# A change to a kernel

A Trainium2 kernel in raw Bass. Each change is traced through the code before it is run; then its result is given, and at the end why.

## The inputs

From the reference program:

~~~python
D_MODEL = 1024
BATCH = 1
SEQ = 256
DEPTH = 2
DEC_BATCH = 8
DEC_SEQ = 1
PAST_LEN = 2048
PAGE_SIZE = 128
D_MIX = D_MODEL
D_CONV = D_MIX // 2
D_LRU = D_MIX - D_CONV
N_LRU_HEADS = 8
LRU_HEAD_DIM = D_LRU // N_LRU_HEADS
SHORT_CONV_W = 3
LRU_CONV_W = 4
LRU_C = 8.0
D_IN = 3 * D_CONV + 2 * D_LRU
N_MEM = 256
N_MEM_HEADS = 4
MEM_HEAD_DIM = D_MODEL // N_MEM_HEADS
D_FF = 2816
N_EXPERTS = 8
TOP_K = 2
D_FF_EXPERT = 1408
N_DENSE = (DEPTH + 1) // 2
N_MOE = DEPTH // 2
EPS = 1e-6
kernel_name = 'hybrid_shortconv_rglru_xattn_moe_step'
~~~

The reference program's inputs, by name, type and shape:

~~~text
x_prompt: float32 [1, 256, 1024]
x_sample: float32 [8, 1, 1024]
state_shortconv: float32 [2, 8, 2, 512]
state_lru_conv: float32 [2, 8, 3, 512]
state_lru_h: float32 [2, 8, 512]
cache_mem_k: float32 [2, 8, 256, 4, 256]
cache_mem_v: float32 [2, 8, 256, 4, 256]
mem_prompt: float32 [1, 256, 1024]
norm_mix: float32 [2, 1024]
w_in: float32 [2, 1024, 2560]
w_short_conv: float32 [2, 3, 512]
w_lru_conv: float32 [2, 4, 512]
b_lru_conv: float32 [2, 512]
w_lru_a: float32 [2, 8, 64, 64]
b_lru_a: float32 [2, 512]
w_lru_x: float32 [2, 8, 64, 64]
b_lru_x: float32 [2, 512]
lru_lambda: float32 [2, 512]
norm_conv_out: float32 [2, 512]
norm_lru_out: float32 [2, 512]
w_mix_out: float32 [2, 1024, 1024]
norm_xattn: float32 [2, 1024]
norm_mem: float32 [2, 1024]
w_q: float32 [2, 1024, 1024]
w_k: float32 [2, 1024, 1024]
w_v: float32 [2, 1024, 1024]
w_o: float32 [2, 1024, 1024]
norm_ffn: float32 [2, 1024]
w_ff_gate: float32 [1, 1024, 2816]
w_ff_up: float32 [1, 1024, 2816]
w_ff_down: float32 [1, 2816, 1024]
w_router: float32 [1, 1024, 8]
w_moe_gate: float32 [1, 8, 1024, 1408]
w_moe_up: float32 [1, 8, 1024, 1408]
w_moe_down: float32 [1, 8, 1408, 1024]
norm_final: float32 [1024]
~~~

## The kernel

This version passes the check below. Parts that the changes do not touch are left out, as marked.

~~~python
import concourse.bass as bass
from concourse import mybir
from contextlib import ExitStack
import numpy as np
D = 1024
KT = D // 128
SEQ, DEC = 256, 8
T = SEQ + DEC
DEPTH = 2
G = 4
NZ = 20
MEM = 256
# ... lines 13 to 15 left out
E, FE = 8, 1408
FET = FE // 128
EPS = 1e-6
AREA = 20392
RAWS = 4
CW = 3072
DNW = 2816
DW = 2048
# ... lines 24 to 29 stand in the diff
SEL = 128 + 2 * 8 + 2
K_OF = ((0, 1, 2, 3), (1, 2, 3))
IN_AT, V_AT, K_AT, MIX_AT, Q_AT, O_AT = (0, 61), (10, 71), (14, 75), (18, 78), (22, 82), (26, 86)
K_NEXT, GU0, DOWN0, DOWN_END, MOE0 = 30, 31, 53, 61, 90
def places(l):
# ... lines 35 to 40 left out
UPW, DNQ = FE // 4, D // 4
# ... lines 42 to 50 left out
def moe_width(u):
    return moe_rows(u)[1] * (D if moe_phase(u)[0] == "down" else FE)
# ... lines 53 to 60 left out
_w = dict(g_mix=8, g_x=8, g_mem=8, g_ffn=8, g_fin=8, w_sc=12, w_lc=16, b_lc=4, b_a=4, b_x=4, lam=4,
          g_co=4, g_lo=4, st_sc=64, st_lc=96, st_h=32)
PK = {}
# ... lines 64 to 70 left out
def build(nc, x_in, mem_in, pk_in, dense_in, gu_in, down_in, moe_in, lru_in, router_in, cache_in,
# ... lines 72 to 76 left out
    with ctx:
        def sb(name, shape, dt=f32):
            return ctx.enter_context(nc.sbuf_tensor(name, shape, dt))
        def sem(name):
            return ctx.enter_context(nc.semaphore(name))
        raw = sb("raw", [128, RAWS, CW])
        whi = [sb(f"whi{i}", [128, HW], f32r) for i in range(4)]
        whi_at = nc.sbuf_base - 16 * HW
        wlo = [sb(f"wlo{i}", [128, HW], f32r) for i in range(4)]
        wlo_at = nc.sbuf_base - 16 * HW
        wcache = [nc.alloc_sbuf_tensor_at(f"wcache{i}{j}", [128, DW], f32, offset=o + 4 * DW * i)
                  for i in range(3) for j, o in enumerate((whi_at, wlo_at))]
        wide = [nc.alloc_sbuf_tensor_at(f"wide{i}", [128, CW], f32, offset=o + 4 * CW * i)
                for i in range(2) for o in (whi_at, wlo_at)]
        x = sb("x", [128, KT, T])
        a_hi = sb("a_hi", [128, KT, T], f32r)
        a_lo = sb("a_lo", [128, KT, T], f32r)
        pk = sb("pk", [128, DEPTH, NPK])
# ... lines 95 to 100 stand in the diff
        spt = sb("spt", [128, 4, DEPTH, G])
        rt = sb("rt", [128, T])
        rstd = sb("rstd", [128, T])
        stat = sb("stat", [128, 64])
        rcol = sb("rcol", [128, 4])
        area = sb("area", [128, AREA])
        probe = nc.sbuf_base
        base = probe - AREA * 4
        def at(name, offset, shape, dt=f32):
# ... lines 110 to 120 left out
        kts = [at(f"kt{i}", o, [128, KT, MEM]) for i, o in enumerate((24576, 16384))]
        vt = at("vt", 32768, [128, MT, D])
        z = at("z", 40960, [128, NZ, T])
        sq = at("sq", 40960, [128, KT, T])
        xc, rg, ig, av = (at(nm, 62080 + 4224 * i, [128, G, T]) for i, nm in enumerate(("xc", "rg", "ig", "av")))
        th = at("th", 40960, [128, G, T])
        hs = at("hs", 45184, [128, G, T])
        hf = at("hf", 71040, [128, KT, T])
# ... lines 129 to 136 left out
        o_s = at("o_s", 75008, [128, D])
# ... lines 138 to 145 left out
        ht = at("ht", 0, [128, 2, 2, D], f32r)
        hts = at("hts", 16384, [128, D], f32r)
# ... lines 148 to 151 left out
        oht = at("oht", 41984, [128, 2, 2, T], f32r)
# ... lines 153 to 156 left out
        sq_f = at("sq_f", 54592, [128, KT, T])
# ... lines 158 to 192 left out
        ps = ctx.enter_context(nc.psum_tensor("ps", [128, 8, 512], f32))
        raw_full = [sem(f"raw_full{i}") for i in range(RAWS)]
        spare_full = [sem(f"spare_full{i}") for i in range(2)]
        tail_full = [sem(f"cache_in_tails{i}") for i in range(2)]
        w_full = [sem(f"cache_in_w{i}") for i in range(6)]
        hi_done, lo_done, pe_done, evac = sem("hi_done"), sem("lo_done"), sem("pe_done"), sem("evac")
        s_mem = [sem(f"mem_in{i}") for i in range(2)]
        s_x = [sem(f"x_in{i}") for i in range(4)]
        s_first, s_gain = sem("first_half_in"), sem("first_params_in")
        s_par, s_lruw, s_small, s_kv, s_y, s_rw = (sem(n) for n in (
            "params_in", "lru_w_in", "small_out", "kv_out", "y_out", "router_in"))
        x_h, x_l, m_h, m_l, rm_done, rc_mm, rc_cp, gate_s = (sem(n) for n in (
            "stage_in_hi", "stage_in_lo", "mem_hi", "mem_lo", "mem_rstd", "mem_rstd_col_mm", "mem_rstd_col",
            "gate_scaled"))
        consts, dve_c = sem("consts"), sem("dve_chain")
        n_sq, n_ss, n_rt, n_h, n_hi, n_lo = (sem(n) for n in (
            "norm_squares", "norm_sum", "norm_root", "norm_scaled", "norm_hi", "norm_lo"))
        xc_done, gates_mm, gates_act, gate_a, u_w, u_sq = (sem(n) for n in (
            "xc_done", "gates_mm", "gates_act", "lru_a_done", "lru_w_done", "lru_root"))
        gelu_done, sm_done, lruw_zero = sem("gelu_done"), sem("small_ready"), sem("lru_w_zero")
        sc_mm, sc_max, sc_exp, sc_nrm, pt_mm, pt_cp, ov_mm, at_hi, at_lo = (sem(n) for n in (
            "score_mm", "score_max", "score_exp", "probs_ready", "probs_t_mm", "probs_t_ready", "attn_mm",
            "attn_hi", "attn_lo"))
        qm_ready, ss_max, ss_exp, ss_nrm, st_mm, st_cp, so_cp, sot_mm = (sem(n) for n in (
            "qm_ready", "s_score_max", "s_score_exp", "s_probs_ready", "s_probs_t_mm", "s_probs_t_ready",
            "s_attn_copied", "s_attn_t_mm"))
        so_half = sem("s_attn_first_heads")
        comb_ready, sp_ready = sem("combine_weights"), sem("softplus_ready")
        n_fold, pool_c, iu_done, sc_done = (sem(n) for n in (
            "norm_squares_folded", "pool_chain", "lru_gated_input", "short_conv_done"))
        cache_used, zeros, cx_done = sem("cache_used"), sem("masks_zeroed"), sem("short_conv_input")
        silu_done, ff_h = sem("silu_done"), sem("ff_h_ready")
        tk_mm, tk_cp, wr_ready, lg_mm, lg_cp, lt_mm, rk_in, rk_mm, route = (sem(n) for n in (
            "tok_major_mm", "tok_major_copied", "router_split", "logits_mm", "logits_copied", "logits_t_mm",
            "rank_in", "rank_mm", "routed"))
        g_in, g_exp, sp_in, sp_exp, ya_done, gs_cp = (sem(n) for n in (
            "gate_diff", "gate_exp", "softplus_in", "softplus_exp", "ya_ready", "slot_gate_ready"))
        oh_ready, ga_mm, ga_cp, oht_mm, oht_cp, small_mm, small_cp = (sem(n) for n in (
            "onehot_ready", "gather_mm", "gather_copied", "onehot_t_mm", "onehot_t_ready", "first_small_mm",
            "first_small_copied"))
        xs_cp, tok_ss, tok_rt, sel_id = (sem(n) for n in (
# ... lines 234 to 239 stand in the diff
        y_t, y_h, y_l, scat_mm, scat_add = (sem(n) for n in (
            "moe_y_moved", "moe_y_hi", "moe_y_lo", "scatter_mm", "scatter_added"))
        class Chain:
            def __init__(self, eng, s):
                self.eng, self.sem, self.n, self.off = eng, s, 0, 0
            def __call__(self, ins):
                ins.then_inc(self.sem, 1)
                self.n += 1
            def wait(self):
                self.eng.wait_ge(self.sem, self.n + self.off)
        SQUARED = ["mix0", "mem", "co0", "lo0", "xattn0", "ffn0", "mix1", "co1", "lo1", "xattn1", "ffn1", "fin"]
        NORMS = [name for name in SQUARED if name != "ffn1"]
        order = {name: i for i, name in enumerate(NORMS)}
        FOLDED = ["mix0", "mem", "co0", "lo0", "xattn0", "ffn0", "mix1", "co1", "lo1", "xattn1", "ffn1"]
        def y_part(buf, e, q):
            return buf[:, 4 * e + q, 0:DQ]
        def moe_slot(j):
            return raw[:, (MOE0 + j) % RAWS] if j < RAWS else wide[j - RAWS][:]
# ... lines 258 to 264 stand in the diff
            return ps[:, 0:2, :].rearrange("p a (k c) -> p (a k) c", c=128)[:, :, 4 * g:4 * g + 100:33]
        block = ctx.enter_context(nc.Block())
        SPLITS = ["g0", "g1", "fin"]
        STAGES = ["mix0", "xattn0", "ffn0", "mix1", "xattn1", "ffn1"]
        GAIN = dict(mix="g_mix", xattn="g_x", ffn="g_ffn")
# ... lines 270 to 274 left out
        def over_pair(row):
            w = row.shape[-1]
            return row[:].unsqueeze(1).to_broadcast([128, 2, w])
# ... lines 278 to 288 left out
        def _(sp):
# ... lines 290 to 326 left out
            for l in range(DEPTH):
# ... lines 328 to 337 left out
                for i, c in enumerate((4, 5, 2, 3)):
# ... lines 339 to 383 left out
            for j in range(4):
                sp.wait_ge(n_h, nh_of("fin", 2 * j + 2))
                sp.dma_start(y_out[:, 2 * j:2 * j + 2], hf[:, 2 * j:2 * j + 2]).then_inc(s_y, 16)
            sp.wait_ge(s_y, 64)
        @block.gpsimd
        def _(pool):
# ... lines 390 to 405 left out
                fold_chain(pool.tensor_tensor(buf[:, 0:2], buf[:, 0:2], buf[:, 2:4], ALU.add))
                fold_chain.wait()
                pool.tensor_tensor(buf[:, 0], buf[:, 0], buf[:, 1], ALU.add).then_inc(n_fold, 1)
            pool.memset(ones[:], 1.0).then_inc(consts, 1)
# ... lines 410 to 415 stand in the diff
            for l in range(DEPTH):
                IN, V, KX, MIX, Q, O = places(l)
                if l:
                    pool.wait_ge(pe_done, 2 * IN)
                pool.memset(lru_w[:], 0.0).then_inc(lruw_zero, 1)
                pool.wait_ge(lruw_zero, l + 1)
                for m in range(2):
                    for half in range(2):
                        q = slice(64 * half, 64 * half + 64)
# ... lines 425 to 466 left out
                if l:
                    for j in range(4):
# ... lines 469 to 475 left out
                        elif j == 1:
# ... lines 477 to 480 left out
            for j in range(2):
                pool.wait_ge(n_sq, sq_of("fin", j + 1))
                fold_chain(pool.tensor_tensor(sq_f[:, 2 * j], sq_f[:, 2 * j], sq_f[:, 2 * j + 1], ALU.add))
            fold_chain.wait()
            pool.tensor_tensor(sq_f[:, 0], sq_f[:, 0], sq_f[:, 2], ALU.add).then_inc(fin_fold, 1)
        @block.scalar
        def _(act):
# ... lines 488 to 505 left out
            def load_table(function, c=0):
                act.activation(warm[:, c:c + 1], epsb[:], function)
            def square(dst, src):
                act.activation(dst, src, ACT.Square).then_inc(n_sq, 1)
# ... lines 510 to 516 stand in the diff
                    act.activation(dst[:, k:k + 2], src(k), ACT.Copy).then_inc(n_hi, 1)
            def stage_hi(name, dst, k):
                act.activation(dst[:, k], x[:, k], ACT.Copy, scale=stage_gain(name, k)).then_inc(x_h, 1)
            def mem_hi(l, ks):
                for k in ks:
                    c = PK["g_mem"] + k
                    act.activation(m_hi[:, k], memn[:, k], ACT.Copy, scale=pk[:, l, c:c + 1]).then_inc(m_h, 1)
# ... lines 524 to 528 left out
            def attn_hi(l, h):
                act.wait_ge(ov_mm, HEADS * l + h + 1)
                act.activation(a_hi[:, HT * h:HT * h + 2, 0:SEQ], ps[:, 2 + h % 2, :].rearrange(
                    "p (a t) -> p a t", a=2), ACT.Copy).then_inc(at_hi, 1)
            act.wait_ge(consts, 4)
            load_table(ACT.Sqrt)
# ... lines 535 to 537 left out
            for j in range(4):
                act.wait_ge(s_x[j], 16)
                for k in (2 * j, 2 * j + 1):
                    stage_hi("mix0", a_hi, k)
# ... lines 542 to 553 left out
            for l in range(DEPTH):
                IN, V, KX, MIX, Q, O = places(l)
                P = pk[:, l, :]
                root(f"mix{l}", 1.0 / D)
# ... lines 558 to 563 left out
                def mem_root():
                    softplus_exp()
                    act.wait_ge(evac, IN + 1)
                    root("mem", 1.0 / D)
# ... lines 568 to 570 left out
                def sigmoids(t0):
                    def body():
                        for t in (t0, t0 + 1):
                            act.wait_ge(gates_mm, G * l + t + 1)
                            act.activation(rg[:, t], ps[:, 4 + 2 * (t % 2), 0:T], ACT.Sigmoid,
                                           bias=P[:, PK["b_a"] + t:PK["b_a"] + t + 1]).then_inc(gates_act, 1)
                            act.activation(ig[:, t], ps[:, 5 + 2 * (t % 2), 0:T], ACT.Sigmoid,
                                           bias=P[:, PK["b_x"] + t:PK["b_x"] + t + 1]).then_inc(gates_act, 1)
                    return body
                def decay():
                    act.wait_ge(gates_act, 2 * G * (l + 1))
                    act.wait_ge(sp_ready, 2)
                    for t in range(G):
                        act.activation(av[:, t], rg[:, t], ACT.Exp, scale=nsp[:, l, 0, t:t + 1])
                        act.activation(th[:, t], rg[:, t], ACT.Tanh, scale=nsp[:, l, 1, t:t + 1]).then_inc(gate_a, 1)
                    act.wait_ge(gate_a, G * (l + 1))
                    act.activation(rg[:], av[:], ACT.Square).then_inc(a_sq, 1)
                def lru_conv_base():
                    act.wait_ge(evac, IN + 2)
                    for t in range(G):
                        act.activation(xc[:, t], z[:, ZL + t], ACT.Identity,
                                       bias=P[:, PK["b_lc"] + t:PK["b_lc"] + t + 1],
                                       scale=P[:, PK["w_lc"] + 12 + t:PK["w_lc"] + 13 + t]).then_inc(conv_base, 1)
                def short_conv_base():
                    act.wait_ge(cx_done, l + 1)
                    for t in range(G):
                        act.activation(z[:, ZX + t], z[:, ZC + t], ACT.Copy,
                                       scale=P[:, PK["w_sc"] + 8 + t:PK["w_sc"] + 9 + t]).then_inc(conv_base, 1)
                def lru_root():
                    act.wait_ge(u_w, 2 * l + 1)
                    act.activation(th[:], th[:], ACT.Sqrt).then_inc(u_sq, 1)
                def gelu():
                    act.wait_ge(evac, IN + 8)
                    act.activation(z[:, ZG:ZG + G], z[:, ZG:ZG + G], ACT.Gelu_apprx_tanh).then_inc(gelu_done, 1)
                    load_table(ACT.Sqrt)
                def softplus_exp():
                    act.wait_ge(sp_in, 1)
                    act.activation(spt[:, 1], spt[:, 0], ACT.Exp, scale=-1.0).then_inc(sp_exp, 1)
# ... lines 609 to 612 left out
                for j, body in ((1, lru_conv_base), (6, short_conv_base)):
                    do[j] = lambda parts=(do.get(j), body): [fn() for fn in parts if fn]
                for j in range(10):
                    step(0, IN + j, do.get(j), split=l or j)
                def valued(j, body=None):
                    def run():
# ... lines 619 to 622 left out
                        for t in range(MT):
                            ins = act.activation(vt[:, t, j * 256:j * 256 + 256], ps[:, 2 * (k % 2) + t, 0:256],
                                                 ACT.Copy, scale=rcol[:, 2 * t:2 * t + 1])
# ... lines 626 to 661 left out
                def exps(h):
                    act.wait_ge(sc_max, HEADS * l + h + 1)
                    for t in range(2):
                        act.activation(pr[h % 2][:, t], ps[:, 4 + h % 2, t * MEM:(t + 1) * MEM], ACT.Exp,
                                       bias=stat[:, 2 * h + t:2 * h + t + 1],
# ... lines 667 to 681 left out
                for g in range(2):
                    act.activation(a_hi[:, :, SEQ + 4 * g:SEQ + 4 * g + 4], sample_out(g), ACT.Copy).then_inc(at_hi, 1)
# ... lines 684 to 696 left out
                def token_major(j):
                    c = slice(256 * j, 256 * j + 256)
# ... lines 699 to 705 left out
                if l:
# ... lines 707 to 711 left out
                    act.activation(rtk[:, 0:2], ps[:, 0, 0:4].rearrange("p (t c) -> p t c", c=2)[:, :, 0], ACT.Sqrt,
                                   bias=epsb[:, 0:1], scale=1.0 / D).then_inc(tok_rt, 1)
                    act.activation(rtk[0:DEC, 2:3], ps[0:DEC, 0, 4:5], ACT.Sqrt, bias=epsb[0:DEC, 0:1],
                                   scale=1.0 / D).then_inc(tok_rt, 1)
                    load_table(ACT.Exp, 1)
                    token_major(3)
                if l == 0:
# ... lines 719 to 727 left out
                    for k in range(KT):
                        stage_hi("ffn0", a_hi, k)
                    step(0, K_NEXT, lambda: root("ffn0", 1.0 / D))
# ... lines 731 to 740 left out
                    load_table(ACT.Sqrt)
                    def down_done(j):
                        def body():
                            act.wait_ge(evac, DOWN0 + j + 1)
                            stage_hi("mix1", a_hi, j)
# ... lines 746 to 750 left out
            def gathered(n, groups, w):
                for g in groups:
                    act.wait_ge(ga_mm, n * 4 + (g + 1))
                    act.activation(xg[:, 2 * g:2 * g + 2, 0:w], ps[:, gather_bank(g), 0:2 * SLOTS].rearrange(
                        "p (a c) -> p a c", a=2)[:, :, 0:w], ACT.Copy).then_inc(ga_cp, 1)
# ... lines 756 to 761 left out
            with act.Fori(0, rounds) as r:
                for p in range(4):
                    it = r * 4 + p
                    def gate(e):
                        act.wait_ge(moe_used, it * PAIR_CHUNKS + (8 * e + 4))
                        if e == 0:
                            act.wait_ge(gs_cp, it + 1)
                            for a in range(GRP):
                                act.activation(sgm[:, a], ps[:, a, 0:UPW], ACT.Silu,
                                               scale=strip_vs[:, p % 2, a, 1:2]).then_inc(m_silu, 1)
                        else:
                            for a in range(HALF):
                                act.activation(sgm[:, a], ps[:, a, 0:UPW], ACT.Silu,
                                               scale=slot_vs[:, p % 2, 1, 1:2]).then_inc(m_silu, 1)
# ... lines 776 to 780 left out
                    def y_hi():
                        act.wait_ge(moe_used, it * PAIR_CHUNKS + 20)
                        b = y_banks(0)[0]
                        act.activation(a_hi[0:CAPS[0], 0:3, 0:DNQ],
                                       ps[0:CAPS[0], b:b + 2, :].rearrange("p b (q c) -> p (b q) c", c=DNQ)[:, 0:3],
                                       ACT.Copy, scale=slot_vs[0:CAPS[0], p % 2, 0, 0:1]).then_inc(y_h, 1)
                    def y_hi_moved():
                        act.wait_ge(y_t, it + 1)
                        act.activation(a_hi[0:CAPS[0], 3, 0:DNQ], yt[0:CAPS[0]], ACT.Copy).then_inc(y_h, 1)
                    def y_hi_halves():
                        act.wait_ge(moe_used, it * PAIR_CHUNKS + 24)
                        b = y_banks(1)[0]
                        for h in range(HALF):
                            q = slice(64 * h, 64 * h + 64)
                            act.activation(a_hi[q, 4 + 2 * h:6 + 2 * h, 0:DNQ],
                                           ps[q, b, :].rearrange("p (q c) -> p q c", c=DNQ), ACT.Copy,
                                           scale=slot_vs[q, p % 2, 1, 0:1]).then_inc(y_h, 1)
# ... lines 798 to 814 left out
            load_table(ACT.Sqrt)
            for j in range(2):
                act.wait_ge(scat_add, rounds * 32 + (2 * j + 2))
                square(sq_f[:, 2 * j:2 * j + 2], x[:, 2 * j:2 * j + 2])
# ... lines 819 to 825 stand in the diff
        @block.vector
        def _(dve):
            chain = Chain(dve, dve_c)
            def col(l, name, i):
                c = PK[name] + i
                return pk[:, l, c:c + 1]
# ... lines 832 to 854 left out
            def root_reciprocal(name, w=T):
                dve.wait_ge(n_rt, order[name] + 1)
                chain.wait()
                chain(dve.reciprocal(rstd[:, 0:w], rt[:, 0:w]))
                chain.wait()
# ... lines 860 to 869 left out
            def mem_lo(l, ks):
                for k in ks:
                    dve.wait_ge(m_h, KT * l + k + 1)
                    dve.scalar_tensor_tensor(out=m_lo[:, k], in0=memn[:, k], scalar=col(l, "g_mem", k),
# ... lines 874 to 878 left out
            stage_lo("mix0", a_hi, a_lo, range(KT))
# ... lines 880 to 886 left out
            def softplus():
# ... lines 888 to 890 left out
                chain(dve.reciprocal(spt[:, 3], spt[:, 2]))
# ... lines 892 to 909 left out
                for i, c in enumerate((-8.0, 8.0)):
                    dve.tensor_scalar(nsp[:, :, i, :], spt[:, 2], c, None, ALU.mult).then_inc(sp_ready, 1)
            def keys(l, j, k):
                return dve.tensor_tensor(kts[l][:, 2 * j:2 * j + 2], banks(k, MEM), over_pair(rstm), ALU.mult)
            for l in range(DEPTH):
# ... lines 915 to 918 left out
                root_reciprocal(f"mix{l}")
# ... lines 920 to 922 left out
                def conv_tap(dst, src, name, state, taps, tap):
                    chain.wait()
                    s = taps - 1 - tap
                    for t in range(G):
                        w = col(l, name, 4 * tap + t)
# ... lines 928 to 960 left out
                def mem_rstd():
                    dve.wait_ge(n_rt, order["mem"] + 1)
                    dve.reciprocal(rstm[:], rt[:, 0:MEM]).then_inc(rm_done, 1)
# ... lines 964 to 982 left out
                def group_norm(name, src, gain):
                    root_reciprocal(name)
                    for k in range(G):
                        dve.scalar_tensor_tensor(out=src[:, k], in0=src[:, k], scalar=col(l, gain, k), in1=rstd[:],
                                                 op0=ALU.mult, op1=ALU.mult).then_inc(n_h, 1)
# ... lines 988 to 1058 left out
                def attn_lo(h):
                    dve.wait_ge(at_hi, 6 * l + h + 1)
                    dve.tensor_tensor(a_lo[:, HT * h:HT * h + 2, 0:SEQ],
                                      ps[:, 2 + h % 2, :].rearrange("p (a t) -> p a t", a=2),
                                      a_hi[:, HT * h:HT * h + 2, 0:SEQ].bitcast(f32), ALU.subtract).then_inc(at_lo, 1)
# ... lines 1064 to 1105 left out
                dve.tensor_tensor(a_lo[:, 6:8, 0:SEQ], ps[:, 3, :].rearrange("p (a t) -> p a t", a=2),
                                  a_hi[:, 6:8, 0:SEQ].bitcast(f32), ALU.subtract).then_inc(at_lo, 1)
# ... lines 1108 to 1141 left out
                if l == 0:
# ... lines 1143 to 1146 left out
                    def gated(off, j, last=False):
                        k = GU0 + j
                        dve.wait_ge(pe_done, off * 2 + (2 * k + 1))
                        dve.tensor_tensor(sg[k % 2][:], ps[:, 2 * (k % 2), 0:T], rstd[:], ALU.mult).then_inc(gate_s, 1)
# ... lines 1151 to 1206 left out
            dve.scalar_tensor_tensor(
                out=oh[:, :, 0:CAPS[0]], in0=iot[:, 0:CAPS[0]].unsqueeze(1).to_broadcast([128, 3, CAPS[0]]), scalar=1.0,
                in1=rk_e[:, :, 0:1].to_broadcast([128, 3, CAPS[0]]), op0=ALU.add, op1=ALU.is_equal).then_inc(oh_ready, 1)
# ... lines 1210 to 1266 left out
            chain(dve.tensor_tensor(m2[:], m2[:], gt[:, :, 2:3].to_broadcast([128, 3, E]), ALU.mult))
# ... lines 1268 to 1274 left out
            for w, i in ((128, slice(0, 2)), (DEC, slice(2, 3))):
# ... lines 1276 to 1279 left out
            for w, i in ((128, slice(0, 2)), (DEC, slice(2, 3))):
# ... lines 1281 to 1292 left out
            def slot_values(n, pair, banks):
                slot_v, strip_v, turned_in = slot_vs[:, pair % 2], strip_vs[:, pair % 2], oht[:, pair % 2]
                dve.wait_ge(oht_mm, n + 1)
                for u, w in ((0, CAPS[0]), (1, 2 * CAPS[1])):
                    got = ps[0:w, banks[u], 0:3 * SEL].rearrange("p (i c) -> p i c", c=SEL)
                    both = got[:, :, 128:128 + 2 * E].rearrange("p i (h c) -> p i h c", c=E)
                    dve.tensor_reduce(slot_v[0:w, u, 0:1], both[:, :, :, 2 * pair + u:2 * pair + u + 1], AX.XYZ, ALU.add)
# ... lines 1300 to 1302 left out
                dve.tensor_copy(strip_v[0:CAPS[0]], slot_v[0:CAPS[0], 0].unsqueeze(1).to_broadcast([CAPS[0], GRP, 2]))
# ... lines 1304 to 1306 left out
                for u, w in ((0, CAPS[0]), (1, 2 * CAPS[1])):
                    got = ps[0:w, banks[u], 0:3 * SEL].rearrange("p (i c) -> p i c", c=SEL)
                    dve.tensor_copy(turned_in[0:w, u, 0:SEQ].rearrange("p (i c) -> p i c", c=128), got[:, 0:2, 0:128])
                    ins = dve.tensor_copy(turned_in[0:w, u, SEQ:T], got[:, 2, 0:DEC])
                ins.then_inc(oht_cp, 2)
            rounds = dve.value_load(cnt_i[0:1, 0:1], min_val=1, max_val=3)
            with dve.Fori(0, rounds) as r:
                for p in range(4):
                    it = r * 4 + p
                    def hidden(e):
# ... lines 1317 to 1328 left out
                        else:
                            for a in range(HALF):
                                dve.wait_ge(m_silu, it * (GRP + HALF) + (GRP + a + 1))
                                for h in range(HALF):
                                    q, c = slice(64 * h, 64 * h + 64), UPW * (2 * h + a)
# ... lines 1334 to 1346 left out
                    def y_out():
# ... lines 1348 to 1352 left out
                        dve.scalar_tensor_tensor(
                            out=a_lo[0:96, 0:3, 0:DNQ],
                            in0=ps[0:96, b:b + 2, :].rearrange("p b (q c) -> p (b q) c", c=DNQ)[:, 0:3],
                            scalar=slot_v[0:96, 0, 0:1], in1=a_hi[0:96, 0:3, 0:DNQ].bitcast(f32),
                            op0=ALU.mult, op1=ALU.subtract).then_inc(y_l, 1)
                        y_move(2).then_inc(y_t, 1)
                        dve.wait_ge(y_h, it * 4 + 2)
                        dve.tensor_tensor(a_lo[0:96, 3, 0:DNQ], yt[0:96], a_hi[0:96, 3, 0:DNQ].bitcast(f32),
                                          ALU.subtract).then_inc(y_l, 1)
                    def y_out_halves():
                        b = y_banks(1)[0]
                        for h in range(HALF):
                            q, o = slice(64 * h, 64 * h + 64), slice(64 - 64 * h, 128 - 64 * h)
                            dve.wait_ge(y_h, it * 4 + (3 + h))
                            dve.scalar_tensor_tensor(
                                out=a_hi[o, 4 + 2 * h:6 + 2 * h, 0:DNQ],
                                in0=ps[q, b, :].rearrange("p (q c) -> p q c", c=DNQ), scalar=slot_v[q, 1, 0:1],
                                in1=a_hi[q, 4 + 2 * h:6 + 2 * h, 0:DNQ].bitcast(f32),
                                op0=ALU.mult, op1=ALU.subtract).then_inc(y_l, 1)
                    def scattered(it, last):
                        for f in range(KT):
                            dve.wait_ge(scat_mm, it * 8 + (f + 1))
                            dve.tensor_tensor(x[:, f], x[:, f], ps[:, scatter_bank(f, last), 0:T], ALU.add)\
# ... lines 1376 to 1386 left out
                    if p < 3:
                        slot_values(it + 1, p + 1, (6, 7))
                    hidden(1)
                    hidden_out(1)
# ... lines 1391 to 1403 stand in the diff
                pe.matmul(out, w_hi, m_hi_, start=first, stop=False)
                pe.matmul(out, w_hi, m_lo_, start=False, stop=False)
                return pe.matmul(out, w_lo, m_hi_, start=False, stop=last)
            def chunk(off, k, body):
# ... lines 1408 to 1445 left out
            def values(k, s):
                h = (2 * k + s) % 4
                for t in range(MT):
                    for i in range(4 * s, 4 * s + 4):
                        m = slice(t * 128, t * 128 + 128)
                        w = slice((i - 4 * s) * 256, (i - 4 * s) * 256 + 256)
# ... lines 1452 to 1463 left out
            def first_sum():
                pe.wait_ge(n_fold, 1)
                pe.matmul(ps[:, 4, 0:T], ones[:], sq_x[:, 0], start=True, stop=False)
                pe.wait_ge(n_sq, sq_of("mix0", 4))
                for i in (6, 7):
                    last = pe.matmul(ps[:, 4, 0:T], ones[:], sq_x[:, i], start=False, stop=i == KT - 1)
                last.then_inc(n_ss, 1)
            def folded_sum(name, src, w=T):
                pe.wait_ge(n_fold, FOLDED.index(name) + 1)
                pe.wait_ge(n_rt, order[name])
                pe.matmul(ps[:, 4, 0:w], ones[:], src[:, 0], start=True, stop=True).then_inc(n_ss, 1)
# ... lines 1475 to 1485 left out
            def token_major(j):
                pe.wait_ge(x_l, stage_of("ffn1", 2 * j + 2))
                if j == 0:
                    pe.wait_ge(n_rt, order["xattn1"] + 1)
                elif j < 3:
                    pe.wait_ge(tk_cp, 3 * j)
                b = token_banks(j)
                for t in range(2):
                    c = slice(128 * t, 128 * t + 128)
                    for part, src in enumerate((xb_hi, xb_lo)):
                        for a in range(2):
                            last = pe.transpose(ps[:, b[t], 256 * part + 128 * a:256 * part + 128 * a + 128],
# ... lines 1498 to 1507 left out
            for l in range(DEPTH):
                IN, V, KX, MIX, Q, O = places(l)
                kt = kts[l]
                by_a = proj(a_hi, a_lo, T)
# ... lines 1512 to 1525 left out
                if l:
                    first_chunk(IN, stage_in("mix1"), a_hi, a_lo, T)
# ... lines 1528 to 1546 left out
                def first_gates():
                    pe.wait_ge(s_lruw, 64 * (l + 1))
                    pe.wait_ge(xc_done, l + 1)
                    pe.wait_ge(n_rt, order["mix1" if l else "mem"] + 1)
# ... lines 1551 to 1626 left out
                def sample_outputs(b0):
                    vals = [cached(DEC + b0 + u) for u in range(4)]
                    for h in range(HEADS):
                        for m in range(MT):
                            for u in range(4):
# ... lines 1632 to 1634 left out
                                last = pe.matmul(ps[g:g + 32, h // 2, (h % 2) * 256:(h % 2) * 256 + 256],
                                                 ptm[:, m, h, b, :], vals[u](o),
                                                 start=b < 4 and m == 0 and h % 2 == 0, stop=b >= 4 and m == MT - 1,
                                                 skip_group_check=True)
# ... lines 1639 to 1671 left out
                first_chunk(O, lambda p: pe.wait_ge(at_lo, 6 * l + (5 if p < 3 else 6)), a_hi, a_lo, T)
# ... lines 1673 to 1678 left out
                if l == 0:
# ... lines 1680 to 1682 left out
                    first_chunk(GU0, stage_in("ffn0"), a_hi, a_lo, T)
# ... lines 1684 to 1688 left out
            for i in range(3):
                pe.matmul(ps[:, 2, 0:128], ident[:], ones[:], start=True, stop=True)
# ... lines 1691 to 1698 left out
            for i, (c0, w) in enumerate(TT):
                last = pe.matmul(ps[0:w, 0, 2 * i:2 * i + 2], sq[:, 0, c0:c0 + w], ones[:, 0:2], start=True, stop=True)
# ... lines 1701 to 1710 left out
            def gather_group(g, w=CAPS[0]):
                for a in range(2):
                    f = slice((2 * g + a) * 128, (2 * g + a) * 128 + 128)
                    out = ps[:, gather_bank(g), a * SLOTS:a * SLOTS + w]
                    for part in range(2):
                        for i in range(2):
                            pe.matmul(out, ht[:, i, part, f], oh[:, i, 0:w], start=i == 0 and part == 0, stop=False)
                    last = pe.matmul(out, hts[:, f], oh[:, 2, 0:w], start=False, stop=True)
                last.then_inc(ga_mm, 1)
            def gather_small():
                w, c = CAPS[1], SLOT0[1]
                for k in range(KT):
                    f = slice(k * 128, k * 128 + 128)
                    out = ps[:, 7, k * w:k * w + w]
                    for part in range(2):
                        for i in range(2):
                            pe.matmul(out, ht[:, i, part, f], oh[:, i, c:c + w], start=i == 0 and part == 0, stop=False)
                    last = pe.matmul(out, hts[:, f], oh[:, 2, c:c + w], start=False, stop=True)
                last.then_inc(small_mm, 1)
            def slots(banks):
                for u, w in ((0, CAPS[0]), (1, 2 * CAPS[1])):
                    for i in range(3):
                        last = pe.matmul(ps[0:w, banks[u], i * SEL:i * SEL + SEL],
                                         oh[:, i, SLOT0[u]:SLOT0[u] + w], sel[:, i], start=i == 0, stop=i == 2,
                                         skip_group_check=True)
# ... lines 1736 to 1741 left out
            with pe.Fori(0, rounds) as r:
                for p in range(4):
                    it = r * 4 + p
                    def moe_chunk(u):
                        kind, e, j = moe_phase(u)
                        if u == 0 and p:
                            pe.wait_ge(y_l, r * 16 + (4 * p - 2))
                        if u < 4:
                            pe.wait_ge(ga_cp, it * 4 + (u + 1))
                        elif u == 4:
                            pe.wait_ge(oht_cp, it * 2 + 2)
                            pe.wait_ge(scat_add, it * 8 + 8)
                        elif u == 8:
# ... lines 1755 to 1757 left out
                        elif u == 12:
                            pe.wait_ge(hm_done, it * 2 + 1)
                            pe.wait_ge(hx_cp, it * 6 + 3)
                        elif u == 16:
                            pe.wait_ge(m_silu, it * (GRP + HALF) + (GRP + HALF))
                        elif u == 20:
# ... lines 1764 to 1770 left out
                        span, n, depth = (D, DNQ, FET) if kind == "down" else (FE, UPW, KT)
                        for i in range(count):
                            k = k0 + i
                            for a in range((GRP, HALF)[e]):
                                for g in range(4):
# ... lines 1776 to 1780 left out
                                    q = slice(32 * g, 32 * g + 32)
                                    if kind == "down":
                                        out = ps[q, y_banks(e)[a // 2], n * (a % 2):n * (a % 2) + n]
                                        tokens = hx[e][:, k, t:t + 32]
                                    else:
                                        out = ps[q, a + (GRP if kind == "up" else 0), 0:n]
                                        tokens = xg[:, k, SLOT0[e] + t:SLOT0[e] + t + 32]
                                    last = pe.matmul(out, tokens, w[:, c:c + n],
                                                     start=k == 0 and (kind != "down" or a != 1), stop=k == depth - 1,
                                                     skip_group_check=True)
                        last.then_inc(moe_used, 1)
                    def turn(e):
                        pe.wait_ge(hm_done, it * 2 + (e + 1))
                        pe.wait_ge(oht_cp, it * 2 + (2 if e == 0 or p == 3 else 4))
                        for t0, t1, b in ((0, 5, 6), (5, 10, 7), (10, 11, 5)):
                            for f in range(t0, t1):
                                w = CAPS[0]
# ... lines 1798 to 1824 stand in the diff
                            gather_group(1)
                            pe.wait_ge(tk_cp, 12)
                        moe_chunk(u)
                        if p == 0 and u < 2:
                            gather_group(u + 2)
# ... lines 1830 to 1835 left out
                        if p and u == 1:
                            scatter(r * 4 + (p - 1), p - 1)
# ... lines 1838 to 1843 left out
                            turn(1)
                        if u == 20 and p < 3:
                            for g in range(4):
                                gather_group(g, SLOTS)
# ... lines 1848 to 1862 stand in the diff
    a = {k: np.asarray(v) for k, v in inputs.items()}
    c = np.ascontiguousarray
    def rows(w, k):
        return w.reshape(*w.shape[:-2], k, 128, w.shape[-1]).swapaxes(-3, -2)
# ... lines 1867 to 1898 left out
    for u in (*range(8), *range(16, 20)):
        k0, count = moe_rows(u)
        part = mats[moe_chunk_of(u) // 4][:, :, k0:k0 + count]
        moe[:, moe_chunk_of(u), :, 0:moe_width(u)] = part.reshape(E, 128, moe_width(u))
# ... lines 1903 to 1906 left out
    vc = a["cache_mem_v"].reshape(DEPTH, DEC, MT, 128, D).transpose(0, 1, 3, 2, 4).reshape(DEPTH, DEC, 128, DW)
    ins = dict(x_in=x_in, mem_in=mem_in, pk_in=np.stack(packs, axis=1), dense_in=np.concatenate(layers), gu_in=gu,
               down_in=down, moe_in=moe, lru_in=lru, router_in=router, cache_in=np.concatenate([kc, vc], axis=1))
    outs = dict(y_out=(128, KT, T), k_out=(DEPTH, 128, KT, MEM), v_out=(DEPTH, 128, MT, D),
# ... lines 1911 to 1917 left out
    y = r["y_out"].transpose(1, 0, 2).reshape(D, T).T
# ... lines 1919 to 1921 left out
    def part(name, n):
        return s[:, OC[name]:OC[name] + n]
    return (c(y[None, 0:SEQ]), c(y[SEQ:T, None]), c(part("p_sc", 2)[:, None]), c(part("p_lc", 3)[:, None]),
            c(part("p_h", 1)), c(k_mem), c(v_mem),
            c(part("s_sc", 16).reshape(DEPTH, 2, DEC, 512).swapaxes(1, 2)),
            c(part("s_lc", 24).reshape(DEPTH, 3, DEC, 512).swapaxes(1, 2)), c(part("s_h", 8)))
~~~

## The check

Each version is built for the chip and then run in the instruction-level simulator with its race detector on. The run must end, and the outputs must be finite and agree with the reference within bounds. A version can fail by a data race, a semaphore race, a deadlock, NaN or inf, wrong values, a read of memory that it has not written, or a refusal by the build. The simulator fills memory that was never written with NaN and refuses most reads of bytes that still belong to an earlier tile.

## Change 1, to the kernel above

~~~diff
--- before.py
+++ after.py
@@ -24,6 +24,7 @@
 DQ = 256
 TT = ((0, 128), (128, 128), (256, 8))
 PAIR_CHUNKS = 24
+QT = T // 4
 CACHES = 16
 WARM = 12
 HW = 1536
@@ -95,6 +96,7 @@
         ones = sb("ones", [128, 128])
         ident = sb("ident", [128, 128])
         epsb = sb("epsb", [128, 1])
+        share = sb("share", [128, 128])
         warm = sb("warm", [128, 2])
         sml = sb("sml", [128, G, NOC])
         nsp = sb("nsp", [128, DEPTH, 2, G])
@@ -234,6 +236,8 @@
             "ffn_in_samples", "token_sums", "token_roots", "slot_select_ident"))
         conv_base, a_sq = sem("conv_base"), sem("lru_a_squared")
         fin_g, gs_sum, fin_fold = sem("final_gain"), sem("slot_sums"), sem("final_squares_folded")
+        shared = sem("share_matrix")
+        fin_r, fin_spread = sem("final_root_inverse"), sem("final_root_spread")
         moe_full = [sem(f"moe_chunk_in{i}") for i in range(MOE_SLOTS)]
         moe_used, m_silu, hm_done, hx_mm, hx_cp = (sem(n) for n in (
             "moe_chunk_used", "moe_silu", "moe_hidden", "moe_ht_mm", "moe_ht_copied"))
@@ -258,7 +262,7 @@
         def y_banks(e):
             return (0, 1) if e == 0 else (3, 4)
         def scatter_bank(f, last):
-            return (0, 1, 5, 6)[f % 4] if last else 3 + f % 4
+            return (0, 1, 2, 5, 6, 7, 4, 3)[f] if last else 3 + f % 4
         def gather_bank(g):
             return (2, 5, 6, 7)[g]
         def sample_out(g):
@@ -410,6 +414,7 @@
             pool.memset(ident[:], 0.0).then_inc(consts, 1)
             pool.memset(epsb[:], EPS).then_inc(consts, 1)
             pool.wait_ge(consts, 3)
+            pool.memset(share[:], 1.0 / 32).then_inc(shared, 1)
             pool.affine_select(out=ident[:], in_=ident[:], compare_op=ALU.not_equal, fill=1.0, base=0,
                                pattern=[[-1, 128]], channel_multiplier=1).then_inc(consts, 1)
             fold("mix0", sq_x, 2)
@@ -510,7 +515,7 @@
             def root(name, scale):
                 w = MEM if name == "mem" else T
                 act.wait_ge(n_ss, order[name] + 1)
-                act.activation(rt[:, 0:w], ps[:, 2 if name == "fin" else 4, 0:w], ACT.Sqrt, bias=epsb[:, 0:1], scale=scale).then_inc(n_rt, 1)
+                act.activation(rt[:, 0:w], ps[:, 4, 0:w], ACT.Sqrt, bias=epsb[:, 0:1], scale=scale).then_inc(n_rt, 1)
             def norm_hi(name, src, dst, ks=range(0, KT, 2)):
                 for k in ks:
                     act.wait_ge(n_h, nh_of(name, k + 2))
@@ -819,7 +824,8 @@
             for k in range(4, KT):
                 act.wait_ge(scat_add, rounds * 32 + (k + 1))
                 square(sq_f[:, k], x[:, k])
-            root("fin", 1.0 / D)
+            act.wait_ge(n_ss, order["fin"] + 1)
+            act.activation(rt[:, 0:QT], ps[:, 0, 0:QT], ACT.Sqrt, bias=epsb[:, 0:1], scale=1.0 / D).then_inc(n_rt, 1)
             for k in range(4, KT):
                 c = PK["g_fin"] + k
                 act.activation(hf[:, k], x[:, k], ACT.Copy, scale=pk[:, 0, c:c + 1]).then_inc(fin_g, 1)
@@ -1391,13 +1397,16 @@
                     y_out()
                     y_out_halves()
                 scattered(r * 4 + 3, True)
-            root_reciprocal("fin")
+            dve.wait_ge(n_rt, order["fin"] + 1)
+            dve.reciprocal(rstd[:, 0:QT], rt[:, 0:QT]).then_inc(fin_r, 1)
+            dve.wait_ge(fin_spread, 1)
             for k in range(4):
-                dve.scalar_tensor_tensor(out=hf[:, k], in0=x[:, k], scalar=col(0, "g_fin", k), in1=rstd[:],
+                dve.scalar_tensor_tensor(out=hf[:, k], in0=x[:, k], scalar=col(0, "g_fin", k), in1=ps[:, 1, 0:T],
                                          op0=ALU.mult, op1=ALU.mult).then_inc(n_h, 1)
             for k in (4, 6):
                 dve.wait_ge(fin_g, k - 2)
-                dve.tensor_tensor(hf[:, k:k + 2], hf[:, k:k + 2], over_pair(rstd), ALU.mult).then_inc(n_h, 2)
+                dve.tensor_tensor(hf[:, k:k + 2], hf[:, k:k + 2], ps[:, 1, 0:T].unsqueeze(1).to_broadcast([128, 2, T]),
+                                  ALU.mult).then_inc(n_h, 2)
         @block.tensor
         def _(pe):
             def mm3(out, w_hi, w_lo, m_hi_, m_lo_, first, last):
@@ -1798,27 +1807,37 @@
                                 last = pe.transpose(ps[:, b, (f - t0) * w:(f - t0) * w + w],
                                                     hm[0:w, f * 128:f * 128 + 128], ident[0:w, 0:w])
                             last.then_inc(hx_mm, 1)
+                    def scatter_large(f, bank, turned_in):
+                        w = slice((f % 2) * 128, (f % 2) * 128 + 128)
+                        for j, part in enumerate((a_hi, a_lo)):
+                            pe.matmul(ps[:, bank, 0:T], y_part(part, 0, f // 2)[0:96, w], turned_in[0:96, 0], start=j == 0,
+                                      stop=False)
+                    def scatter_small(f, bank, turned_in):
+                        w = slice((f % 2) * 128, (f % 2) * 128 + 128)
+                        pe.matmul(ps[:, bank, 0:T], y_part(a_hi, 1, f // 2)[:, w], turned_in[:, 1], start=False,
+                                  stop=True).then_inc(scat_mm, 1)
                     def scatter(it, p):
-                        last_pair = p == 3
-                        turned_in = oht[:, p % 2]
-                        if not last_pair:
-                            pe.wait_ge(ga_cp, it * 4 + 7)
-                            pe.wait_ge(y_l, it * 4 + 4)
+                        pe.wait_ge(ga_cp, it * 4 + 7)
+                        pe.wait_ge(y_l, it * 4 + 4)
                         for f in range(KT):
-                            if last_pair and f == 0:
-                                pe.wait_ge(y_l, it * 4 + 2)
                             if f >= 4:
                                 pe.wait_ge(scat_add, it * 8 + (f + 5))
-                            w = slice((f % 2) * 128, (f % 2) * 128 + 128)
-                            parts = [(y_part(a_hi, 0, f // 2)[0:96, w], turned_in[0:96, 0]),
-                                     (y_part(a_lo, 0, f // 2)[0:96, w], turned_in[0:96, 0]),
-                                     (y_part(a_hi, 1, f // 2)[:, w], turned_in[:, 1])]
-                            for j, (y, tokens) in enumerate(parts):
-                                if last_pair and j == 2 and f in (0, 4):
-                                    pe.wait_ge(y_l, it * 4 + (3 + f // 4))
-                                last = pe.matmul(ps[:, scatter_bank(f, last_pair), 0:T], y, tokens, start=j == 0,
-                                                 stop=j == 2)
-                            last.then_inc(scat_mm, 1)
+                            scatter_large(f, scatter_bank(f, False), oht[:, p % 2])
+                            scatter_small(f, scatter_bank(f, False), oht[:, p % 2])
+                    def scatter_end(it, p):
+                        pe.wait_ge(y_l, it * 4 + 2)
+                        for f in range(7):
+                            if f == 2:
+                                pe.wait_ge(ga_cp, it * 4 + 5)
+                            scatter_large(f, scatter_bank(f, True), oht[:, p % 2])
+                        for f in range(KT):
+                            if f == 0:
+                                pe.wait_ge(y_l, it * 4 + 3)
+                            elif f == 4:
+                                pe.wait_ge(y_l, it * 4 + 4)
+                            elif f == 7:
+                                scatter_large(f, scatter_bank(f, True), oht[:, p % 2])
+                            scatter_small(f, scatter_bank(f, True), oht[:, p % 2])
                     for u in range(PAIR_CHUNKS):
                         if p == 0 and u == 0:
                             pe.wait_ge(scat_add, it * 8 + 8)
@@ -1848,15 +1867,23 @@
                         if u == 20 and p == 3:
                             pe.wait_ge(oh_ready, it + 3)
                             gather_group(0)
-                scatter(r * 4 + 3, 3)
+                scatter_end(r * 4 + 3, 3)
             pe.wait_ge(n_rt, order["fin"])
-            for k in (4, 0, 5, 6, 7):
+            for k in (4, 5, 6, 7, 0):
                 if k:
                     pe.wait_ge(n_sq, sq_of("fin", k - 1))
                 else:
                     pe.wait_ge(fin_fold, 1)
-                last = pe.matmul(ps[:, 2, 0:T], ones[:], sq_f[:, k], start=k == 4, stop=k == KT - 1)
+                for g in range(4):
+                    last = pe.matmul(ps[32 * g:32 * g + 32, 0, 0:QT], ones[:, 0:32], sq_f[:, k, QT * g:QT * g + QT],
+                                     start=k == 4, stop=k == 0, skip_group_check=True)
             last.then_inc(n_ss, 1)
+            pe.wait_ge(shared, 1)
+            pe.wait_ge(fin_r, 1)
+            for g in range(4):
+                q = slice(32 * g, 32 * g + 32)
+                last = pe.matmul(ps[:, 1, QT * g:QT * g + QT], share[q], rstd[q, 0:QT], start=True, stop=True)
+            last.then_inc(fin_spread, 1)
 def kernel(**inputs):
     import concourse.bacc as bacc
     from concourse.bass_utils import run_bass_kernel_spmd as run
~~~

### Trace

1. The diff in order.
 - QT = T // 4 = 264 // 4 = 66.
 - New SBUF tile `share` [128,128] fp32, 512 bytes per partition, placed before `area`.
 - New semaphores `shared`, `fin_r`, `fin_spread`.
 - `scatter_bank(f, True)` becomes (0,1,2,5,6,7,4,3)[f].
 - Pool gets a memset of `share` to 1/32.
 - `root` loses its "fin" bank; the final root reads bank 0, columns 0:66.
 - DVE: reciprocal on 66 columns, wait on `fin_spread`, products read `ps[:, 1, 0:T]`.
 - PE: `scatter` is split; `scatter_end` serves the last pair; final sums go in four column tiles of bank 0; the spread goes through `share` into bank 1.

2. Space. `share` adds 512 bytes per partition. `area` is 81568 bytes, `raw` 49152, `whi` and `wlo` 49152 together, `x`/`a_hi`/`a_lo` 25344; these make 205216. `pk` and others are partly unprinted, so the total is not formed. Growth is small. `base = probe - AREA * 4` follows `area`, so the aliases move with it.

3. `share` on Pool. `pool.wait_ge(consts, 3)`, then the memset increments `shared`, then `affine_select` takes consts to 4. The memset writes SBUF, legal for Pool, and touches no other tile. PE waits `shared` >= 1 before reading. Nothing else increments it.

4. New last-pair banks: f=0..7 in 0,1,2,5,6,7,4,3, all distinct. Who used each before? In the last pair, down e=0 writes banks 0 and 1, and down e=1 writes 3 (`y_banks`). Bank 2 at p=3 takes the u=20 `gather_group(0)`, since `gather_bank(0)` is 2. Banks 5, 6, 7 take `turn` outputs: (6,7,5).

5. Banks 0 and 1. Readers are `y_hi` (ACT), `y_out` and `y_move` (DVE). `scatter_end` waits `y_l` >= it*4+2. The second `y_l` comes from the DVE subtraction after `y_move(2)`, after `wait_ge(y_h, it*4+2)`, so ACT's reads and its `a_hi[..,3]` copy are done. DVE is in-order, but does the increment of y_l cover `y_move`'s read? `y_move(2).then_inc(y_t, 1)` completes before ACT's second `y_h`. The first `y_l`, which reads banks 0 and 1, is counted in the 2. Closed. Writes to `a_lo` columns 0:3 and 3 are the same two counts.

6. Bank 2 at f=2: is it free? `if f == 2: pe.wait_ge(ga_cp, it * 4 + 5)`. With it = 4r+3 the next gather's first group is number (it+1)*4+1 = it*4+5, copied by ACT `gathered(n, groups, w)`, which increments `ga_cp` once per group and waits `ga_mm` at n*4+g+1. Group 0 at u=20, p=3 is that group. Does ACT's code at p=3 call `gathered` for group 0 before anything dependent on the scatter? Those ACT lines (798 to 814) are left out. The old `scatter` at p<3 waited `ga_cp, it*4+7`, i.e. three next groups, consistent with the numbering. For u<4 of the following round, PE waits it*4+u+1, so count it*4+5 is group 0's copy. PE also issues `gather_group(1)` at the head of p==0, bank 5, printed just above `pe.wait_ge(tk_cp, 12)`.

7. Could ACT's copy of group 0 wait on scattering? If `gathered` for group 0 stood at the start of the next round only, it would still be reachable: ACT would arrive there without needing `scatter_mm`, unless its own body blocks. On the last round a copy past the loop would have to exist; u=20 issues group 0 in every round at p==3, so ACT's copy in the last round must lie within the loop or after it to match. If copied only in the next round's p=0, the last round's wait would hang. The printed `wait_ge(oh_ready, it+3)` shows the group is issued in-loop on every round, the last included, and later rounds' bank 2 reuse needs its copy. Before the change the final sum used bank 2 after the loop with `n_rt`, `n_sq` and `fin_fold` waits; a passing detector there needs the copy to be ordered before, through ACT's program order: `square` after the loop follows ACT's copy. That is consistent with an in-loop copy. The deciding ACT lines are left out.

8. Banks 5, 6, 7 at f=3,4,5. `turn(1)` output in these is read into `hx`; the down chunks for e=1 wait `hx_cp`, on lines left out, but the matmuls consume `hx`, so those waits precede. Bank 7 was not used by the old last scatter. Among its other writers are `turn` (5,10,7), `gather_group(3)` and slots banks (6,7) for p<3; at p=3 the next `slots` banks are unprinted. `gather_small` writes bank 7: at p=0 of a round or before. If at p=3 the next round's slots used bank 7, DVE's readout sits in `slot_values`; under `if p < 3` it is (6,7). All of these have readers on DVE or ACT preceding `y_out` or `hx` consumption.

9. Banks 4 and 3 at f=6 and f=7. `y_banks(1)` = (3,4): for e=1, a is in range(HALF)=0,1, so `a // 2` = 0, and the output goes to bank 3 only. Bank 4 thus is free of y. Its up-phase use is `a + GRP`: with GRP = 3, e=0 up uses 3,4,5 and e=1 up uses 3,4, read by DVE `hidden(1)` before `y_out`. f=6 writes bank 4 after y_l count 2. Fine. Bank 3 is read by `y_hi_halves` and `y_out_halves`; f=7 large waits until y_l reaches it*4+4, the last half. Closed.

10. Small parts. f=0..3 use q = f//2 = 0,1, slots 4 and 5, which `y_out_halves` h=0 fills (4:6), y_l = +3. f=4..7 use 6 and 7, h=1, +4. ACT's hi halves precede through y_h. Accumulation: in each bank large has start on j=0, then small has stop; groups in different banks stay open together, and the Trainium skill's PSUM page says bits clear only in the written bank. f=7 opens bank 3 then closes. Correct sums.

11. scat_add: the removed waits at f>=4 guarded reuse of four banks; with eight banks none is needed. Next round p=0,u=0 waits `scat_add >= it*8+8`, which with it=4(r+1) is all of the earlier round plus the initial 8 offset. But next round's head `gather_group(1)` writes bank 5, before or after that wait? The wait stands at `if p == 0 and u == 0`, ahead of `gather_group(1)`. The order closes banks 5, 6, 7.

12. DVE `scattered(it, True)` reads `scatter_bank(f, last)` after scat_mm it*8+f+1, increasing in f order, matching PE's small loop. PE writing bank f+1 while DVE reads bank f: distinct.

13. Final sums. Bank 0 holds f=0's scatter; k=4 waits sq_of("fin",3), the first fin square counts. ACT squares for k 0..1 wait `scat_add` >= rounds*32+2, so bank 0 and bank 1 were read by DVE. With k=4's wait on n_sq k-1 = 3: fin squares are 0..3 as two pairs, then 4.. singly, so 2 pair increments + singles: 4→3, 5→4, 6→5, 7→6. Total 6, matches. k=0 waits fin_fold, sum of 0..3. Order 4,5,6,7,0: start at 4, stop at 0.

14. Column tiles: outputs at partitions 32g, M=32, columns 0:66. Each is its own quadrant, so first_mm per quadrant is independent. All 128 rows of ones, contract K=128. Row q of quadrant g holds the sum for tokens 66g..66g+65. Different column tiles may share a bank. fp32 slices: 66*4=264 bytes aligned.

15. ACT sqrt reads all 128 partitions of bank 0 after n_ss; n_ss fires on the last matmul, g=3, and matmuls complete in order. `rt`, `rstd` written on 0:66. Reciprocal waits n_rt. Earlier `rstd` readers are DVE ones. The removed `chain.wait()`: could DVE's old read of `rt` or `rstd` overlap? Those precede the MoE loop with many waits. Closed.

16. Spread: `share[q]` K=32, M=128, value 1/32; `rstd[q, 0:66]` same partitions; sum of 32 equal values/32 = value. Output bank 1 columns 66g..66g+65, each start=True. The four matmuls lie in four row tiles. They target the same bank 1 and all quadrants. The Trainium skill's PSUM page says different row tiles cannot access one bank at once, and that software must separate them; nothing lies between the four here. first_mm bit clearing is harmless, since no group accumulates. The collision is a question: would the check flag a PSUM conflict? These are PE-only writes on one queue, to disjoint columns, with no semaphore between.

17. Row-tile evidence elsewhere: `ps[q, ...]` in the MoE are column tiles, and `sample_outputs` likewise; no printed passing line places different row tiles in one bank back to back. `gather` with [0:96] uses one position. So the hazard is real on hardware: error at four or more fp32 columns, here 66. The detector of this check is described as reporting a PSUM bank conflict as a race, though whether it models two matmuls on one queue is not shown.

18. Products: `in1=ps[:, 1, 0:T]` with in0 SBUF, one PSUM input, legal; broadcast likewise. DVE alone reads bank 1 after `fin_spread`, which PE never writes again. hf waits remain.

19. Weighing. Arithmetic, counts and bank handovers close on printed lines, except ACT's copy of the bank 2 group and the `hx_cp` waits of step 8. The riskiest access is the four row-tile matmuls into bank 1, which nothing but TensorE's program order separates; a simulator that runs the queue in order gives exact values, yet the bank rule is broken as the Trainium skill states it. The forecast leans to a pass, with the bank conflict as the main way to fail.

Verdict before the run: it passes the check (chance of passing: 62 in 100).

### Result

The version failed with a data race.

~~~text
PsumBankConflict: PSUM bank conflict (core 0): PE WRITE(ps) and the earlier PE WRITE(ps) both use PSUM bank 1, partitions 0-31, and nothing orders them: the earlier instruction is PE instruction #7543 and engine PE is only synchronized with PE instructions through #7542. PSUM collision: two Tensor Engine matmuls from different row tiles (stationary operands at SBUF partitions 0 and 32, tiling mode 32x128) write the same PSUM bank quadrant (partitions 0-127 and 0-127) without ordering. The PE array runs different row tiles of one tiling mode concurrently; on trn2 this is NRT error 1004 (PSUM_COLLISION) at 4 or more fp32 columns per matmul and silently wrong sums at 1-2 columns.
Prior Instruction I-11671 :  PE Matmult wait:S[final_root_inverse]>=1 out=[dt.float32@ps_set+512:[[4096, 128], [1, 66]]] in=[dt.float32@rstd_set:[[264, 32], [1, 66]], dt.float32@share_set:[[128, 32], [1, 128]]] start_tensor_calc=True stop_tensor_calc=True tile_size=(32, 128) tile_position=(0, 0) 
Current Instruction I-11672 :  PE Matmult out=[dt.float32@ps_set+578:[[4096, 128], [1, 66]]] in=[dt.float32@rstd_set+8448:[[264, 32], [1, 66]], dt.float32@share_set+4096:[[128, 32], [1, 128]]] start_tensor_calc=True stop_tensor_calc=True tile_size=(32, 128) tile_position=(32, 0) 
~~~

## Trying a fix

Step 16 already found this. Instructions I-11671 and I-11672 are the spread's g = 0 and g = 1, at row positions 0 and 32; columns 0:66 and 66:132 share bank 1. Each row tile needs a completion wait on its predecessor, and DVE needs all four.

~~~diff
--- before.py
+++ after.py
@@ -1400,5 +1400,5 @@
             dve.wait_ge(n_rt, order["fin"] + 1)
             dve.reciprocal(rstd[:, 0:QT], rt[:, 0:QT]).then_inc(fin_r, 1)
-            dve.wait_ge(fin_spread, 1)
+            dve.wait_ge(fin_spread, 4)
             for k in range(4):
                 dve.scalar_tensor_tensor(out=hf[:, k], in0=x[:, k], scalar=col(0, "g_fin", k), in1=ps[:, 1, 0:T],
@@ -1883,6 +1883,8 @@
             for g in range(4):
                 q = slice(32 * g, 32 * g + 32)
-                last = pe.matmul(ps[:, 1, QT * g:QT * g + QT], share[q], rstd[q, 0:QT], start=True, stop=True)
-            last.then_inc(fin_spread, 1)
+                if g:
+                    pe.wait_ge(fin_spread, g)
+                pe.matmul(ps[:, 1, QT * g:QT * g + QT], share[q], rstd[q, 0:QT], start=True,
+                          stop=True).then_inc(fin_spread, 1)
 def kernel(**inputs):
     import concourse.bacc as bacc
~~~

Each matmul after g = 0 waits for g completions, so no two row tiles write bank 1 unordered. The increments total 4, matching DVE's wait, and each wait is met by matmuls already issued, so no deadlock arises. Space is unchanged. The remaining risk is a fault hidden in the final DVE products, which read bank 1 directly; their columns and counts close, so a pass is likely. Chance of passing: 88 in 100.

The patched version passed the check.

The pass confirms that the ordered spread and the products that read bank 1 satisfy the check; the patched version was not run on a chip. The patch cures the fault and keeps the change, but gives up any overlap among the four spread matmuls. "Each row tile needs a completion wait on its predecessor" is too narrow: while they share bank 1, a wait or an explicit drain between them serves, and a bank for each row tile would also separate them. No other printed place needs mending.

## Why change 1 failed

Two TensorE writes from different row tiles of one tiling mode into one bank × quadrant need an ordering between them; one queue and disjoint columns do not supply it. The rule is in the message and in the PSUM page that step 16 cites. Before the change the final sum took all 128 partitions of `ones` and `sq_f` and gave every partition all T columns, so that sum had no spread and no 32-row operands.

The trace in hindsight. Step 16 found the fault and left it as a question. Step 17 called the hazard real on hardware, then discounted it because "whether it models two matmuls on one queue is not shown". Step 19 assumed "a simulator that runs the queue in order gives exact values" and forecast a pass.

Exact values would not have been enough. The check runs with its race detector on and fails a data race, and the cited page already leaves synchronization between row tiles to software. Step 17 also says that the detector is described as reporting a PSUM bank conflict, but the printed check names only data races and semaphore races. Its "`gather` with [0:96]" is misnamed: the `[0:96]` slices are in `scatter_large`, while the gather matmuls take all 128 partitions.

Step 14's four column tiles in bank 0 differ: their outputs sit in separate quadrants, so they were rightly closed. The question that steps 6 and 7 left open about bank 2 hid no second fault that the check finds, since the patched version passed with those lines unchanged.

To carry over. When matmuls from different row tiles of one tiling mode would write one quadrant of one PSUM bank, give each row tile its own bank or order the matmuls by completion waits or an explicit drain; disjoint columns and one TensorE queue do not separate them.
